# Gate tail of the PLE stage: gated tiles kept in PSUM, spare banks for the C22 block, per-half weight waits on the tensor engine, and a reordered Vector/Scalar schedule

A Trainium2 kernel in raw Bass, reviewed for correctness before it was run.

## The reference

~~~python
import jax, jax.numpy as jnp
from jax import lax
import numpy as np
D_MODEL = 1024
BATCH = 1
SEQ = 512
DEPTH = 1
D_PLE = 256
N_ATTN_HEADS = 8
HEAD_DIM = 64
D_ATTN = N_ATTN_HEADS * HEAD_DIM
N_GMLP_GROUPS = 8
GMLP_GROUP_DIM = 64
D_GMLP = N_GMLP_GROUPS * GMLP_GROUP_DIM
D_MIX = D_ATTN + D_GMLP
D_IN_PROJ = 3 * D_ATTN + 2 * D_GMLP
D_FF = 4 * D_MODEL
MOBA_BLOCK = 256
MOBA_TOPK = 3
Q_CHUNK = 128
GMLP_CHUNK = 128
ROPE_THETA = 500000.0
ROPE_DIM = HEAD_DIM // 4
NORM_EPS = 1e-6
NEG_INF = -1e30
kernel_name = "hymba_moba_gmlp_hybrid_layer"
def rms_norm(x, g):
    xf = x.astype(jnp.float32)
    y = xf * lax.rsqrt(jnp.mean(xf * xf, axis=-1, keepdims=True) + NORM_EPS)
    return (y * g.astype(jnp.float32)).astype(x.dtype)
def layer_norm(x, g, b):
    xf = x.astype(jnp.float32)
    mu = jnp.mean(xf, axis=-1, keepdims=True)
    xc = xf - mu
    var = jnp.mean(xc * xc, axis=-1, keepdims=True)
    y = xc * lax.rsqrt(var + NORM_EPS) * g.astype(jnp.float32) + b.astype(jnp.float32)
    return y.astype(x.dtype)
def partial_rope(x, pos):
    half = ROPE_DIM // 2
    inv_freq = ROPE_THETA ** (-jnp.arange(half, dtype=jnp.float32) / half)
    ang = pos.astype(jnp.float32)[:, None] * inv_freq[None, :]
    cos = jnp.cos(ang)[None, :, None, :]
    sin = jnp.sin(ang)[None, :, None, :]
    xr = x[..., :ROPE_DIM].astype(jnp.float32)
    x1, x2 = xr[..., :half], xr[..., half:]
    rot = jnp.concatenate([x1 * cos - x2 * sin, x2 * cos + x1 * sin], axis=-1)
    return jnp.concatenate([rot.astype(x.dtype), x[..., ROPE_DIM:]], axis=-1)
def moba_attention(q, k, v):
    B, S, H, Dh = q.shape
    nb = -(-S // MOBA_BLOCK)
    pad = nb * MOBA_BLOCK - S
    k_p = jnp.pad(k, ((0, 0), (0, pad), (0, 0), (0, 0)))
    v_p = jnp.pad(v, ((0, 0), (0, pad), (0, 0), (0, 0)))
    k_blk = k_p.reshape(B, nb, MOBA_BLOCK, H, Dh).transpose(0, 3, 1, 2, 4)
    v_blk = v_p.reshape(B, nb, MOBA_BLOCK, H, Dh).transpose(0, 3, 1, 2, 4)
    k_mean = jnp.mean(k_blk.astype(jnp.float32), axis=3)
    pos = jnp.arange(S)
    own_blk = pos // MOBA_BLOCK
    gate = jnp.einsum('bshd,bhnd->bhsn', q.astype(jnp.float32), k_mean)
    past = jnp.arange(nb)[None, :] < own_blk[:, None]
    gate = jnp.where(past[None, None], gate, NEG_INF)
    topk = min(MOBA_TOPK, nb)
    _, sel = lax.top_k(gate, topk)
    sel_valid = sel < own_blk[:, None]
    scale = HEAD_DIM ** -0.5
    n_qc = S // Q_CHUNK
    qs = q * scale
    q_c = qs.reshape(B, n_qc, Q_CHUNK, H, Dh).transpose(0, 1, 3, 2, 4).reshape(B * n_qc, H, Q_CHUNK, Dh)
    sel_c = sel.reshape(B, H, n_qc, Q_CHUNK, topk).transpose(0, 2, 1, 3, 4).reshape(B * n_qc, H, Q_CHUNK, topk)
    val_c = sel_valid.reshape(B, H, n_qc, Q_CHUNK, topk).transpose(0, 2, 1, 3, 4).reshape(B * n_qc, H, Q_CHUNK, topk)
    b_idx = jnp.repeat(jnp.arange(B, dtype=jnp.int32), n_qc)
    c_idx = jnp.tile(jnp.arange(n_qc, dtype=jnp.int32), B)
    h_ix = jnp.arange(H)[:, None, None]
    n_sel = topk * MOBA_BLOCK
    def query_block(args):
        b, c, qc, selc, validc = args
        kb = k_blk[b]
        vb = v_blk[b]
        k_sel = kb[h_ix, selc]
        v_sel = vb[h_ix, selc]
        s_sel = jnp.einsum('hqd,hqnld->hqnl', qc, k_sel).astype(jnp.float32)
        s_sel = jnp.where(validc[..., None], s_sel, NEG_INF).reshape(H, Q_CHUNK, n_sel)
        i = (c * Q_CHUNK) // MOBA_BLOCK
        k_own = kb[:, i]
        v_own = vb[:, i]
        q_pos = c * Q_CHUNK + jnp.arange(Q_CHUNK)
        k_pos = i * MOBA_BLOCK + jnp.arange(MOBA_BLOCK)
        s_own = jnp.einsum('hqd,hld->hql', qc, k_own).astype(jnp.float32)
        s_own = jnp.where(k_pos[None, None, :] <= q_pos[None, :, None], s_own, NEG_INF)
        probs = jax.nn.softmax(jnp.concatenate([s_sel, s_own], axis=-1), axis=-1).astype(v.dtype)
        p_sel = probs[..., :n_sel].reshape(H, Q_CHUNK, topk, MOBA_BLOCK)
        p_own = probs[..., n_sel:]
        return (jnp.einsum('hqnl,hqnld->hqd', p_sel, v_sel)
                + jnp.einsum('hql,hld->hqd', p_own, v_own))
    o = lax.map(query_block, (b_idx, c_idx, q_c, sel_c, val_c))
    return o.reshape(B, n_qc, H, Q_CHUNK, Dh).transpose(0, 1, 3, 2, 4).reshape(B, S, H * Dh)
def gmlp_spatial_gating(u, gv, ln_g, ln_b, w_s, b_s):
    B, S, _ = gv.shape
    vn = layer_norm(gv, ln_g, ln_b)
    nc = S // GMLP_CHUNK
    vc = vn.reshape(B, nc, GMLP_CHUNK, N_GMLP_GROUPS, GMLP_GROUP_DIM)
    causal = jnp.tril(jnp.ones((GMLP_CHUNK, GMLP_CHUNK), dtype=bool))
    w = jnp.where(causal[None], w_s, 0.0)
    mixed = jnp.einsum('gts,bcsgd->bctgd', w, vc) + b_s.T[None, None, :, :, None]
    return u * mixed.reshape(B, S, D_GMLP)
def setup_inputs(seed: int = 0) -> dict:
    key = jax.random.key(seed)
    ks = jax.random.split(key, 20)
    f32 = jnp.float32
    def nrm(k, shape, scale):
        return jax.random.normal(k, shape, f32) * scale
    def gain(k, shape):
        return 1.0 + 0.05 * jax.random.normal(k, shape, f32)
    return {
        "x": jax.random.normal(ks[0], (BATCH, SEQ, D_MODEL), f32),
        "p": jax.random.normal(ks[1], (DEPTH, BATCH, SEQ, D_PLE), f32),
        "mix_pre_g": gain(ks[2], (DEPTH, D_MODEL)),
        "w_in": nrm(ks[3], (DEPTH, D_MODEL, D_IN_PROJ), D_MODEL ** -0.5),
        "gmlp_ln_g": gain(ks[4], (DEPTH, D_GMLP)),
        "gmlp_ln_b": nrm(ks[5], (DEPTH, D_GMLP), 0.02),
        "w_s": nrm(ks[6], (DEPTH, N_GMLP_GROUPS, GMLP_CHUNK, GMLP_CHUNK), GMLP_CHUNK ** -0.5),
        "b_s": 1.0 + 0.1 * jax.random.normal(ks[7], (DEPTH, N_GMLP_GROUPS, GMLP_CHUNK), f32),
        "attn_out_g": gain(ks[8], (DEPTH, D_ATTN)),
        "gmlp_out_g": gain(ks[9], (DEPTH, D_GMLP)),
        "w_o": nrm(ks[10], (DEPTH, D_MIX, D_MODEL), D_MIX ** -0.5),
        "mix_post_g": gain(ks[11], (DEPTH, D_MODEL)),
        "mlp_pre_g": gain(ks[12], (DEPTH, D_MODEL)),
        "w_up": nrm(ks[13], (DEPTH, D_MODEL, D_FF), D_MODEL ** -0.5),
        "w_down": nrm(ks[14], (DEPTH, D_FF, D_MODEL), D_FF ** -0.5),
        "mlp_post_g": gain(ks[15], (DEPTH, D_MODEL)),
        "w_ple": nrm(ks[16], (DEPTH, D_PLE, D_MODEL), D_PLE ** -0.5),
        "w_ple_gate": nrm(ks[17], (DEPTH, D_MODEL, D_MODEL), D_MODEL ** -0.5),
        "b_ple_gate": nrm(ks[18], (DEPTH, D_MODEL), 0.02),
        "ple_post_g": gain(ks[19], (DEPTH, D_MODEL)),
    }
def reference(x, p, mix_pre_g, w_in, gmlp_ln_g, gmlp_ln_b, w_s, b_s, attn_out_g,
              gmlp_out_g, w_o, mix_post_g, mlp_pre_g, w_up, w_down, mlp_post_g,
              w_ple, w_ple_gate, b_ple_gate, ple_post_g):
    B, S, _ = x.shape
    pos = jnp.arange(S, dtype=jnp.int32)
    h = x
    for i in range(DEPTH):
        hn = rms_norm(h, mix_pre_g[i])
        proj = jnp.einsum('bsd,de->bse', hn, w_in[i])
        q, k, v, u, gv = jnp.split(
            proj, [D_ATTN, 2 * D_ATTN, 3 * D_ATTN, 3 * D_ATTN + D_GMLP], axis=-1)
        q = partial_rope(q.reshape(B, S, N_ATTN_HEADS, HEAD_DIM), pos)
        k = partial_rope(k.reshape(B, S, N_ATTN_HEADS, HEAD_DIM), pos)
        v = v.reshape(B, S, N_ATTN_HEADS, HEAD_DIM)
        attn_out = moba_attention(q, k, v)
        gmlp_out = gmlp_spatial_gating(jax.nn.gelu(u, approximate=False),
                                       jax.nn.gelu(gv, approximate=False),
                                       gmlp_ln_g[i], gmlp_ln_b[i], w_s[i], b_s[i])
        mixed = jnp.concatenate([rms_norm(attn_out, attn_out_g[i]),
                                 rms_norm(gmlp_out, gmlp_out_g[i])], axis=-1)
        h = h + rms_norm(jnp.einsum('bse,ed->bsd', mixed, w_o[i]), mix_post_g[i])
        hn = rms_norm(h, mlp_pre_g[i])
        ff = jnp.square(jax.nn.relu(jnp.einsum('bsd,df->bsf', hn, w_up[i])))
        h = h + rms_norm(jnp.einsum('bsf,fd->bsd', ff, w_down[i]), mlp_post_g[i])
        gate = jax.nn.sigmoid(jnp.einsum('bsd,de->bse', h, w_ple_gate[i]) + b_ple_gate[i])
        ple = jnp.einsum('bsp,pd->bsd', p[i], w_ple[i]) * gate
        h = h + rms_norm(ple, ple_post_g[i])
    return h
_drawn_inputs = setup_inputs
def setup_inputs(seed=0):
    import zlib
    import numpy as np
    out = dict(_drawn_inputs(seed))
    spreads = {}
    factors = {}
    for name, (base, spread) in spreads.items():
        noise = np.random.default_rng([zlib.crc32(name.encode()), seed]).standard_normal(out[name].shape)
        drawn = base * np.exp(spread * noise) if base else spread * noise
        out[name] = __import__('jax').numpy.asarray(drawn.astype(out[name].dtype))
    for name, factor in factors.items():
        out[name] = (out[name] * factor).astype(out[name].dtype)
    return out
~~~

## The kernel before

This version passed the check below.

Parts that the change does not touch are left out, as marked.

~~~python
from contextlib import ExitStack
import concourse.bass as bass
from concourse import mybir
F32 = mybir.dt.float32
F32R = mybir.dt.float32r
BF16 = mybir.dt.bfloat16
ALU = mybir.AluOpType
ACT = mybir.ActivationFunctionType
AXIS_X = mybir.AxisListType.X
P = 128
D = 1024
ROOT_D = 32
SEQ = 512
TT = SEQ // P
KD = D // P
W = 512
HALVES = D // W
HEADS, DH = 8, 64
PAIRS = HEADS // 2
GROUPS, GD = 8, 64
D_PLE = 256
KP = D_PLE // P
D_FF = 4 * D
CHUNKS = D_FF // D
HALF_ROPE = DH // 4 // 2
EPS = 1e-6
NEG = -1e30
KIB = 1024
SCALE = DH ** -0.5
G_GV, G_U, G_V, G_O0, G_O1, G_PLE = range(6)
SLAB_PLE = 5 * KD
SLAB_UP = SLAB_PLE + HALVES * KP
QK_PAIRS = KD
STREAM_UP = SLAB_UP // 2 + QK_PAIRS
STEPS = D_FF // W
LAST = STEPS - 1
SLAB_GATE = SLAB_UP
FIRST_PAIRS = KD // 2
GATE_11, GATE_21, GATE_T1, GATE_T2, GATE_T3, GATE_T4, GATE_22 = range(7)
GATE_SPLITS = (GATE_11, GATE_21, GATE_T1, GATE_T2, GATE_T3, GATE_T4, GATE_22)
GATE_SLOT = (1, 2, 0, 3, 1, 2, 0)
GATE_PRODUCTS = ((0, 0), (0, 1), (1, 0), (1, 1), (2, 0), (3, 0), (2, 1), (4, 0), (3, 1), (5, 0), (4, 1), (6, 0),
                 (5, 1), (6, 1))
GATE_CHAIN, GATE_P1, GATE_E = 2, 0, 4
H2_SPLIT = (0, 1, 2, 3, 5, 7)
GATE_LAST_PART = GATE_P1 + 1
OF_E, OF_S2, OF_S3, OF_S4 = range(4)
GATE_SUMS_SPLIT = ((OF_E, 0), (OF_S2, 0), (OF_E, 1), (OF_S3, 0), (OF_S2, 1), (OF_S3, 1), (OF_S4, 0), (OF_S4, 1))
GATE_SUMS = ((OF_E, 0), (OF_S2, 0), (OF_S3, 0), (OF_S4, 0), (OF_E, 1), (OF_S2, 1), (OF_S3, 1), (OF_S4, 1))
COPY_C11, COPY_E, COPY_CHAIN = range(3)
GATE_COPIES = ((COPY_C11, 0), (COPY_C11, 1), (COPY_E, 0), (COPY_CHAIN, 0), (COPY_E, 1), (COPY_CHAIN, 1))
def gate_split_at(block, part):
    return up_block(STEPS, 0) + 2 * GATE_SPLITS.index(block) + part + 1
def gate_at(i, j):
    return up_block(STEPS, 0) + GATE_PRODUCTS.index((i, j)) + 1
def gate_sum_at(which, j):
    return 4 + GATE_SUMS.index((which, j)) + 1
def gate_sum_split_at(which, j):
    return 4 + GATE_SUMS_SPLIT.index((which, j)) + 1
def gate_copy_at(which, j):
    return 3 * LAST + GATE_COPIES.index((which, j)) + 1
def gate_c22_at(j):
    return 3 * LAST + j + 1
def h2_split_at(i):
    return 2 * TT + H2_SPLIT.index(i) + 1
UP_SLOTS = 4
BLOCK_21, BLOCK_11, BLOCK_T1, BLOCK_T2, BLOCK_T3, BLOCK_22, BLOCK_T4 = range(7)
HALF_T = SEQ // 2
# ... lines 69 to 71 left out
PRODUCTS = 7
KEPT = 1
ADDS = 2 * (PRODUCTS - 1)
BANK_CHAIN, BANK_E, BANK_12, BANK_UP = 0, 2, 4, 6
BANK_OF_PRODUCT = (BANK_CHAIN, BANK_12, BANK_E, BANK_CHAIN, BANK_CHAIN, BANK_CHAIN, BANK_E)
BEGINS_BANK = (True, False, True, False, False, False, False)
T_RING, A_RING = 3, 3
# ... lines 79 to 85 left out
QK_BANK_SUM, QK_BANK_SIDE = 2, 0
QK_Q, QK_K = 0, 1
QK_ORDER = ((QK_Q, 0), (QK_Q, 1), (QK_K, 2), (QK_K, 3), (QK_K, 0), (QK_K, 1), (QK_Q, 2), (QK_Q, 3))
SPLIT_ORDER = (QK_11, QK_T1, QK_T2, QK_T3, QK_22, QK_T4)
# ... lines 90 to 92 left out
WARM_UP_MATMULS = 40
BANK_S, BANK_PT, BANK_O = 3, 5, 7
UNITS = [(0, (0, 1, 2, 3)), (1, (0, 1)), (1, (2, 3))] + [(qt, (pair,)) for qt in (2, 3) for pair in range(PAIRS)]
# ... lines 96 to 105 left out
LAST_BLOCKS, LAST_TILES = (1, 3, 0, 2), (2, 3, 0, 1)
# ... lines 107 to 138 left out
FIRST_RANGES = (range(0, 2), range(2, 4), range(4, KD))
X_PIECES = tuple((t, ks) for ks in FIRST_RANGES for t in range(TT))
FIRST_ORDER = (0, "x0", 1, "x1", "x2", "x3", 2, 3, "x4", "x5", "x6", "x7", 4, 5, "x8", 6, 7, "x9", "x10", "x11")
GATE_TILES = ((0, 0, W), (1, 0, W), (2, W, W), (2, 0, W), (3, W, W), (0, W, W), (3, 0, W),
              (1, W, W // 2), (1, W + W // 2, W // 2))
TOKENS_DONE = (2, 0, 3, 1)
LAST_GATED = len(GATE_TILES) - 1
# ... lines 146 to 149 left out
DRAINS = (0, 1, 4, 2, 3, 5, 6, 7, 16, 17, 18, 19)
EARLY_SPLITS = (KD, KD + 2, KD + 4, KD + 6)
def hymba_layer(nc, x, xT, pT, weights, columns, rope, ws, rows, out):
# ... lines 153 to 155 left out
    FILLED_FF = len(phase1)
    filled2 = {name: FILLED_FF + i + 1 for i, name in enumerate(tail)}
    with ExitStack() as ctx:
# ... lines 159 to 250 left out
        h_spill = nc.dram_tensor("h_spill", (P, TT, D), F32, kind="Internal").ap()
# ... lines 252 to 273 left out
        ple_spill = nc.dram_tensor("ple_spill", (P, TT, D), F32, kind="Internal").ap()
        def ple_of(t):
            return ple_late[t // 2][:, t % 2, :]
        psum = ctx.enter_context(nc.psum_tensor("psum", [P, 8, W], F32))
# ... lines 278 to 299 left out
        def sem(name):
            return ctx.enter_context(nc.semaphore(name))
# ... lines 302 to 410 left out
        FIRST_LAST = PRODUCTS * LAST
# ... lines 412 to 450 left out
        PLACE_OF_C = {C_11: (0, 0), C_22: (1, 1), C_12: (0, 1), C_21: (1, 0)}
# ... lines 452 to 461 left out
        def h2_block(token_half, k_half, j):
            return h2T[token_half][:, 4 * k_half:4 * k_half + 4, j * P:(j + 1) * P]
        def gate_act(place_, token_half, k_half, j):
            t = 2 * token_half + j
            return place_[:, 4 * k_half:4 * k_half + 4, t * P:(t + 1) * P]
        def gate_sum_source(which, j):
            return (gate_e[:, j], gate_s2[:, j], h2_block(1, 0, j), h2_block(0, 1, j))[which]
        PLACE_OF_GATE_SUM = {OF_E: (1, 0), OF_S2: (0, 0), OF_S3: (0, 1), OF_S4: (1, 0)}
        def gate_result(i):
            t, c0, width = GATE_TILES[i]
            if i == LAST_GATED:
                return psum[:, GATE_LAST_PART, 0:width]
            bank = (GATE_E if c0 else GATE_P1 if t < 2 else GATE_CHAIN) + t % 2
            return psum[:, bank, 0:width]
        def down_result(t):
            first = bank2["down", 2 * t]
            return psum[:, first:first + 2, :].rearrange("p a n -> p (a n)")
        block = ctx.enter_context(nc.Block())
        @block.vector
        def _(dve):
            nc.vector.memset(warm[:], 1.0).then_inc(warm_set, 1)
            count = [0]
            def drained_by_dve(instruction, name):
                instruction.then_inc(dve_drained, 1)
                count[0] += 1
                drained[name] = (dve_drained, count[0])
            def split_lo(gain, source, place_at):
# ... lines 489 to 492 left out
                else:
                    nc.vector.scalar_tensor_tensor(out=w_lo[:, place_at, :], in0=source, scalar=gain,
                                                   in1=high, op0=ALU.mult, op1=ALU.subtract
                                                   ).then_inc(slab_lo, 1)
            def split(slab):
# ... lines 498 to 592 left out
            def qk_sum(i):
# ... lines 594 to 608 left out
                nc.vector.scalar_tensor_tensor(out=target, in0=psum[:, bank + j, :], scalar=scale[:, t:t + 1],
                                               in1=target, op0=ALU.mult, op1=how).then_inc(qk_summed, 1)
            splits(EARLY_SPLITS[0])
            splits(EARLY_SPLITS[1])
            dve.wait_ge(xT_lo_done, len(X_PIECES))
            xs_sum(SUM_E, x_block(1, 0), x_block(1, 1), ALU.subtract, 1)
            xs_sum(SUM_S3, x_block(0, 0), x_block(1, 0), ALU.subtract, 2)
# ... lines 616 to 645 left out
            for t in range(TT):
                nc.vector.tensor_scalar(u[:, t, :], u[:, t, :], rstd_gm[:, t:t + 1], None,
                                        ALU.mult).then_inc(gm_scaled, 1)
            qkT_lo(0)
            qkT_lo(1)
# ... lines 651 to 699 left out
            def attn_columns(qt):
# ... lines 701 to 704 left out
                nc.vector.tensor_tensor(attn[:].rearrange("p (a q) -> p a q", a=PAIRS),
                                        psum[:, BANK_O, :].rearrange("p (a q) -> p a q", a=PAIRS),
                                        inverse_turned, ALU.mult).then_inc(attn_ready, 1)
            def attn_sum(qt):
                dve.wait_ge(at_squared, qt + 1)
# ... lines 710 to 718 left out
            def attn_scale(qt):
# ... lines 720 to 722 left out
                nc.vector.tensor_tensor(by_pair, by_pair, scale[:, None, :].to_broadcast([P, PAIRS, P]),
                                        ALU.mult).then_inc(at_scaled, 1)
            def attn_lo(qt):
                cut = slice(qt * P, (qt + 1) * P)
# ... lines 727 to 762 left out
            def block_split_lo(step, j):
                q = up_block(step, j)
                dve.wait_ge(block_hi, q + 1)
                nc.vector.tensor_tensor(up_lo[q % UP_SLOTS][:], block_source(step, j),
                                        up_hi[q % UP_SLOTS][:].bitcast(F32), ALU.subtract).then_inc(block_lo, 1)
            row_maxima(0)
            splits(G_O0 * KD + 2)
# ... lines 770 to 880 left out
            def c_sum(step, which):
                target = source = c_block(step, *PLACE_OF_C[which])
                j, copied, bank, how = {C_11: (BLOCK_11, 1, 0, ALU.add), C_22: (BLOCK_T3, 2, 0, ALU.subtract),
                                        C_12: (BLOCK_22, 3, 1, ALU.subtract)}[which]
                dve.wait_ge(c_copied, 3 * (step - 1) + copied)
                dve.wait_ge(up_filled, up_block(step, j) + 1)
                bank = up_bank(BANK_UP + bank)
                if which == C_12:
                    nc.vector.tensor_tensor(target, bank, c_copy[:], how).then_inc(c_summed, 1)
                else:
                    nc.vector.tensor_tensor(target, source, bank, how).then_inc(c_summed, 1)
            def t_split_lo(n):
                dve.wait_ge(t_hi_done, n + 1)
# ... lines 894 to 921 left out
            def add_product(n):
# ... lines 923 to 925 left out
                for j in range(2):
# ... lines 927 to 931 left out
                    if step == 0 and i == 3:
                        nc.vector.tensor_scalar(part, bank, -1.0, None, ALU.mult).then_inc(product_added, 1)
                    elif step == 0 and i in (0, 2, 5):
                        nc.vector.tensor_copy(part, bank).then_inc(product_added, 1)
# ... lines 936 to 1002 left out
            c_sum(LAST, C_12)
            def gate_split_lo(block, part):
                dve.wait_ge(block_hi, gate_split_at(block, part))
                high, low = gate_places(block)
                nc.vector.tensor_tensor(gate_half(low, part), gate_source(block, part),
                                        gate_half(high, part).bitcast(F32), ALU.subtract).then_inc(block_lo, 1)
            gate_split_lo(GATE_11, 0)
            last_a_lo(LAST_TILES[0])
# ... lines 1011 to 1018 left out
            def add_mlp(t):
# ... lines 1020 to 1022 left out
                nc.vector.scalar_tensor_tensor(out=acc[:, t, :], in0=acc[:, t, :] if t < 2 else down_result(t),
                                               scalar=rstd_dn[:, t:t + 1], in1=mlp_gain[:],
                                               op0=ALU.mult, op1=ALU.mult).then_inc(dn_normed, 1)
                dve.wait_ge(h_loaded[t], 16)
                dve.wait_ge(dn_normed, t + 1)
# ... lines 1028 to 1048 left out
                    dve.wait_ge(x_summed, gate_sum_at(OF_S2, j))
                    first, second, how = h2_block(0, 1, j), gate_s2[:, j], ALU.add
                nc.vector.tensor_tensor(gate_sum_source(which, j), first, second, how).then_inc(x_summed, 1)
            def h2_sum_split_lo(which, j):
                dve.wait_ge(sum_hi_done, gate_sum_split_at(which, j))
                token_half, k_half = PLACE_OF_GATE_SUM[which]
                nc.vector.tensor_tensor(gate_act(actT_lo, token_half, k_half, j), gate_sum_source(which, j),
                                        gate_act(actT_hi, token_half, k_half, j).bitcast(F32), ALU.subtract
                                        ).then_inc(sum_lo_done, 1)
            def gate_c22(j):
                dve.wait_ge(c_copied, gate_copy_at(COPY_E, j))
                dve.wait_ge(up_filled, gate_at(4, j))
                part = acc[:, 2 + j, W:2 * W]
                nc.vector.tensor_tensor(part, part, psum[:, GATE_CHAIN + j, :], ALU.subtract).then_inc(c_summed, 1)
            def gate_fold(j):
                dve.wait_ge(c_copied, gate_copy_at(COPY_CHAIN, j))
                if j == 0:
                    bank = psum[:, GATE_E, :]
                    nc.vector.tensor_tensor(bank, bank, acc[:, 0, W:2 * W], ALU.subtract).then_inc(gate_folded, 1)
                    return
                width, bank = width_of(LAST_GATED), psum[:, GATE_E + 1, :]
                dve.wait_ge(sig_done, 2)
                nc.vector.tensor_tensor(psum[:, GATE_LAST_PART, 0:width], bank[:, width:W],
                                        acc[:, 1, W + width:2 * W], ALU.subtract).then_inc(gate_folded, 1)
                nc.vector.tensor_tensor(bank[:, 0:width], bank[:, 0:width], acc[:, 1, W:W + width], ALU.subtract
                                        ).then_inc(gate_folded, 1)
            def gate_ple(i):
                t, c0, width = GATE_TILES[i]
                cut = slice(c0, c0 + width)
                dve.wait_ge(sig_done, i + 1)
                if i in (0, 2):
                    dve.wait_ge(ple_loaded[t // 2], 16)
                gated = acc[:, t, cut]
                nc.vector.tensor_tensor(gated, acc[:, t, cut], ple_of(t)[:, cut], ALU.mult).then_inc(pl_gated, 1)
            GAINED = tuple(range(len(GATE_TILES)))
            def gain_ple(i):
                if i == GAINED[0]:
                    dve.wait_ge(post_loaded, 48)
                t, c0, width = GATE_TILES[i]
                cut = slice(c0, c0 + width)
                dve.wait_ge(pl_gated, i + 1)
                gated = acc[:, t, cut]
                nc.vector.tensor_tensor(ple_of(t)[:, cut], gated, ple_gain[:, cut], ALU.mult
                                        ).then_inc(pl_gained, 1)
            def add_ple(i):
                t, c0, width = GATE_TILES[i]
                cut = slice(c0, c0 + width)
                dve.wait_ge(pl_rstd, TOKENS_DONE.index(t) + 1)
                dve.wait_ge(pl_gained, GAINED.index(i) + 1)
                nc.vector.scalar_tensor_tensor(out=h[:, t, cut], in0=ple_of(t)[:, cut],
                                               scalar=rstd_pl[:, t:t + 1], in1=h[:, t, cut],
                                               op0=ALU.mult, op1=ALU.add).then_inc(out_ready, 1)
            def tail_down(d):
                t, half = divmod(d, HALVES)
                part = acc[:, t, half * W:(half + 1) * W]
                if d == 0:
                    dve.wait_ge(product_added, ADDS * LAST)
# ... lines 1106 to 1109 left out
            tail_down(1)
            gate_split_lo(GATE_21, 1)
            tail_down(2)
            add_mlp(0)
            tail_down(3)
            gate_split_lo(GATE_T1, 0)
            gate_split_lo(GATE_T1, 1)
            add_mlp(1)
            h2_split_lo(0)
# ... lines 1119 to 1122 left out
            add_mlp(3)
            gate_split_lo(GATE_T2, 0)
            h2_sum(OF_E, 0)
            h2_sum(OF_S2, 0)
            h2_sum(OF_S3, 0)
            h2_sum_split_lo(OF_E, 0)
            gate_split_lo(GATE_T2, 1)
            h2_sum_split_lo(OF_S2, 0)
            h2_sum(OF_S4, 0)
            gate_split_lo(GATE_T3, 0)
            h2_split_lo(5)
            h2_sum(OF_E, 1)
            h2_sum(OF_S2, 1)
            h2_sum(OF_S3, 1)
            h2_sum_split_lo(OF_E, 1)
            gate_split_lo(GATE_T3, 1)
            h2_sum_split_lo(OF_S3, 0)
            h2_sum_split_lo(OF_S2, 1)
            h2_sum(OF_S4, 1)
            gate_ple(0)
            gate_ple(1)
            gate_split_lo(GATE_T4, 0)
            gain_ple(0)
            gate_split_lo(GATE_T4, 1)
            gate_fold(0)
            gain_ple(1)
            h2_sum_split_lo(OF_S3, 1)
            h2_sum_split_lo(OF_S4, 0)
            h2_split_lo(7)
            gate_c22(0)
            gate_split_lo(GATE_22, 0)
            gate_split_lo(GATE_22, 1)
            h2_sum_split_lo(OF_S4, 1)
            gate_ple(2)
            gate_fold(1)
            gain_ple(2)
            gate_ple(3)
            gain_ple(3)
            gate_c22(1)
            add_ple(2)
            add_ple(3)
            gate_ple(4)
            gain_ple(4)
            gate_ple(5)
            gain_ple(5)
            gate_ple(6)
            add_ple(0)
            add_ple(5)
            gain_ple(6)
            gate_ple(7)
            gate_ple(8)
            gain_ple(7)
            add_ple(4)
            add_ple(6)
            gain_ple(8)
            add_ple(1)
            add_ple(7)
            add_ple(8)
        @block.scalar
        def _(act):
            act.dma_start(cols[:], columns).then_inc(cols_loaded, 16)
            act.wait_ge(constants_set, 1)
            nc.scalar.activation(table_loaded, minus_half[:, 0:1], ACT.Copy)
            def split_hi(slab, gain, source, place_at):
                if gain is None:
                    nc.scalar.activation(w_hi[:, place_at, :], source, ACT.Copy).then_inc(slab_hi, 1)
                else:
# ... lines 1190 to 1208 left out
            squares = {}
            def square(source, sums, done, scale=1.0):
                if junk_written:
                    act.wait_ge(*junk_written[-1])
# ... lines 1213 to 1238 left out
            def proj_drain(n):
# ... lines 1240 to 1247 left out
                elif group == G_U:
                    if t == 0:
                        act.wait_ge(xT_lo_done, len(X_PIECES))
                    last = nc.scalar.activation(u[:, t, :], bank, ACT.Gelu, scale=rstd)
                else:
# ... lines 1253 to 1495 left out
            norm_h1(1)
            act.wait_ge(pv_done, len(UNITS))
            act.dma_start(pT_raw[:], pT).then_inc(pT_loaded, 16)
            square_out(2, 0)
# ... lines 1500 to 1526 left out
            def copy_c(step, copied):
# ... lines 1528 to 1531 left out
                if copied == 3 and step > 1:
                    act.wait_ge(c_summed, 3 * (step - 1))
                nc.scalar.activation(target, up_bank(BANK_UP + bank), ACT.Copy).then_inc(c_copied, 1)
            def relu_c(step, which):
                target = c_block(step, *PLACE_OF_C[which])
# ... lines 1537 to 1540 left out
                else:
                    act.wait_ge(c_summed, 3 * (step - 1) + which)
                nc.scalar.activation(target, source, ACT.Relu).then_inc(relu_done, 1)
                act.wait_ge(relu_done, 4 * step + which)
# ... lines 1545 to 1620 left out
            for step in range(LAST):
# ... lines 1622 to 1650 left out
                if up < LAST:
# ... lines 1652 to 1655 left out
                    block_split_hi(up + 1, BLOCK_11)
            def gate_split_hi(block, part):
                if block == GATE_11:
                    act.wait_ge(gate_y_loaded[part], first_load + 16)
# ... lines 1660 to 1672 left out
                else:
                    act.wait_ge(up_filled, gate_at({GATE_T3: 0, GATE_T4: 1, GATE_22: 2}[block], 1))
                nc.scalar.activation(gate_half(gate_places(block)[0], part), gate_source(block, part), ACT.Copy
                                     ).then_inc(block_hi, 1)
# ... lines 1677 to 1710 left out
            def h2_split_hi(i):
# ... lines 1712 to 1714 left out
                drained["h2T", i] = (hn_hi_done, h2_split_at(i))
            def h2_sum_split_hi(which, j):
                act.wait_ge(x_summed, gate_sum_at(which, j))
                if which == OF_S4:
# ... lines 1719 to 1726 left out
            def seed_chain(j):
                if j == 0:
                    act.wait_ge(bias_loaded, 16)
                act.wait_ge(product_added, adds_until(FIRST_LAST - 1) - 1 + j)
                nc.scalar.activation(psum[:, GATE_CHAIN + j, :], gate_bias_row[:, 0:W], ACT.Copy
                                     ).then_inc(gate_seeded, 1)
            def seed_e(j):
                if j == 0:
                    act.wait_ge(late_added, bias_sum_added)
                    act.wait_ge(dn_normed, 4)
                nc.scalar.activation(psum[:, GATE_E + j, :], gate_bias_row[:, W:2 * W], ACT.Copy
                                     ).then_inc(gate_seeded, 1)
            def gate_copy(which, j):
                product, target, bank = {COPY_C11: (0, psum[:, GATE_P1 + j, :], GATE_CHAIN),
                                         COPY_E: (2, acc[:, 2 + j, W:2 * W], GATE_E),
                                         COPY_CHAIN: (3, acc[:, j, W:2 * W], GATE_CHAIN)}[which]
                if which == COPY_C11:
                    act.wait_ge(dn_normed, 3)
                act.wait_ge(up_filled, gate_at(product, j))
                nc.scalar.activation(target, psum[:, bank + j, :], ACT.Copy).then_inc(c_copied, 1)
            def sigmoid(i):
                t, c0, width = GATE_TILES[i]
                z = acc[:, t, c0:c0 + width]
                j = t % 2
                if t >= 2 and c0:
                    act.wait_ge(c_summed, gate_c22_at(j))
                    nc.scalar.activation(z, z, ACT.Sigmoid).then_inc(sig_done, 1)
                else:
                    act.wait_ge(up_filled, gate_at(6 if c0 else 1 if t < 2 else 5, j) + (i == LAST_GATED))
                    nc.scalar.activation(z, gate_result(i), ACT.Sigmoid).then_inc(sig_done, 1)
            def square_ple(i):
                t, c0, width = GATE_TILES[i]
                act.wait_ge(pl_gated, i + 1)
                square(acc[:, t, c0:c0 + width], ss_pl[:, i:i + 1], pl_squared)
            seed_down(4)
            seed_down(5)
            gate_split_hi(GATE_21, 0)
            gate_split_hi(GATE_21, 1)
            seed_chain(0)
            seed_chain(1)
            square_down(0)
            seed_down(6)
            seed_down(7)
            gate_split_hi(GATE_T1, 0)
            gate_split_hi(GATE_T1, 1)
            square_down(1)
            square_down(2)
# ... lines 1774 to 1780 left out
            square_down(3)
            gate_split_hi(GATE_T2, 0)
            gate_copy(COPY_C11, 0)
            gate_copy(COPY_C11, 1)
            h2_copy_raw(4)
            h2_copy_raw(5)
            h2_split_hi(5)
            seed_e(0)
            seed_e(1)
            h2_sum_split_hi(OF_E, 0)
            gate_split_hi(GATE_T2, 1)
            h2_sum_split_hi(OF_S2, 0)
            gate_split_hi(GATE_T3, 0)
            h2_copy_raw(6)
            h2_copy_raw(7)
            h2_split_hi(7)
            gate_split_hi(GATE_T3, 1)
            h2_sum_split_hi(OF_E, 1)
            h2_sum_split_hi(OF_S3, 0)
            h2_sum_split_hi(OF_S2, 1)
            gate_copy(COPY_E, 0)
            sigmoid(0)
            sigmoid(1)
            gate_copy(COPY_CHAIN, 0)
            gate_split_hi(GATE_T4, 0)
            gate_split_hi(GATE_T4, 1)
            h2_sum_split_hi(OF_S3, 1)
            h2_sum_split_hi(OF_S4, 0)
            square_ple(0)
            square_ple(1)
            gate_copy(COPY_E, 1)
            gate_split_hi(GATE_22, 0)
            gate_split_hi(GATE_22, 1)
            h2_sum_split_hi(OF_S4, 1)
            sigmoid(2)
            gate_copy(COPY_CHAIN, 1)
            square_ple(2)
            sigmoid(3)
            square_ple(3)
            sigmoid(4)
            sigmoid(5)
            square_ple(4)
            square_ple(5)
            sigmoid(6)
            sigmoid(7)
            square_ple(6)
            sigmoid(8)
            square_ple(7)
            square_ple(8)
        @block.gpsimd
        def _(pool):
            done = [0]
            def after(instruction):
                done[0] += 1
# ... lines 1835 to 1848 left out
            def rstd(target, sums, n, ready, halves=None):
# ... lines 1850 to 1854 left out
                after(nc.gpsimd.tensor_scalar(tmp, sums, 1.0 / n, EPS, ALU.mult, ALU.add))
                nc.gpsimd.tensor_tensor(target, tmp, minus_half[:, 0:width], ALU.pow).then_inc(ready, 1)
                pool.wait_ge(ready, passed(ready))
            seen = {}
# ... lines 1859 to 1872 left out
            token_rstd(3)
            nc.gpsimd.tensor_scalar(neg_rstd_x, rstd_x, -1.0, None, ALU.mult).then_inc(x_rstd, 1)
            norm_rstd(2)
            norm_rstd(3)
# ... lines 1877 to 1961 left out
            def add_gate(block, part):
# ... lines 1963 to 1967 left out
                else:
                    before = {GATE_T1: GATE_11, GATE_T2: GATE_T1, GATE_T4: GATE_T2}[block]
                    pool.wait_ge(block_lo, gate_split_at(before, part))
                added = late_added if block == GATE_T3 else gate_y_added[part]
                nc.gpsimd.dma_start(gate_source(block, part), weights[gate_in_stream(pair)], accum_op=ALU.add
# ... lines 1973 to 1991 left out
            def partial_sum(i):
                t = GATE_TILES[i][0]
                partial = ple_partial[:, t:t + 1]
                before = partial if i != gate_tiles_of(t)[0] else D * EPS
                pool.wait_ge(pl_squared, i + 1)
                after(nc.gpsimd.tensor_scalar(partial, ss_pl[:, i:i + 1], before, None, ALU.add))
            def ple_rstd(t):
                last_tile = gate_tiles_of(t)[-1]
                pool.wait_ge(pl_squared, last_tile + 1)
                after(nc.gpsimd.tensor_scalar(ple_mean, ss_pl[:, last_tile:last_tile + 1], ple_partial[:, t:t + 1],
                                              1.0 / D, ALU.add, ALU.mult))
# ... lines 2003 to 2015 left out
        def _(sp):
# ... lines 2017 to 2052 left out
            def up_pairs(step, half):
                target = raw_of(step)[half]
                if step > 1:
                    j = BLOCK_22 if half else BLOCK_T4
                    sp.wait_ge(block_lo, up_block(step - 1, j) + 1)
                    sp.wait_ge(block_summed, 4 * (step - 1))
                for i in range(2):
                    sp.dma_start(target[:, 2 * i:2 * i + 2, :], weights[up_in_stream(step, 2 * half + i)]
                                 ).then_inc(up_raw_loaded[half], 16)
            def gate_y(part):
                if part == 0:
                    sp.wait_ge(block_lo, up_block(LAST, BLOCK_22) + 1)
                    sp.wait_ge(block_summed, 4 * LAST)
                sp.dma_start(gate_source(GATE_11, part), weights[gate_in_stream(part)]
                             ).then_inc(gate_y_loaded[part], 16)
            def gate_x(block, part):
                if block == GATE_21:
                    sp.wait_ge(block_lo, up_block(LAST, BLOCK_T4) + 1)
                    pair = 2 + part
                elif block == GATE_T3:
                    sp.wait_ge(block_lo, gate_split_at(GATE_21, part))
                    pair = 4 + part
                else:
                    sp.wait_ge(block_lo, gate_split_at(GATE_T3, part))
                    pair = 6 + part
                sp.dma_start(gate_source(block, part), weights[gate_in_stream(pair)]
# ... lines 2079 to 2084 left out
            def o_raw(step, i, rows, half):
# ... lines 2086 to 2089 left out
                sp.dma_start(raw_o[turn_o % 2][:], weights[down_in_stream(step, rows, half)]
                             ).then_inc(o_raw_loaded[turn_o % 2], 16)
            sp.wait_ge(pv_done, len(UNITS))
            up_pairs(0, 1)
            sp.wait_ge(slab_lo, SLAB_GATE)
# ... lines 2095 to 2104 left out
            o_raw(0, 0, 1, 0)
            sp.wait_ge(block_lo, UP_SLOTS)
            up_pairs(1, 0)
            o_raw(0, 1, 0, 1)
# ... lines 2109 to 2132 left out
            sp.dma_start(ple_late[0][:], ple_spill[:, 0:2, :]).then_inc(ple_loaded[0], 16)
            sp.dma_start(ple_gain[:], rows["gate"][:, 1, :]).then_inc(post_loaded, 16)
            gate_x(GATE_22, 0)
            gate_x(GATE_22, 1)
            sp.dma_start(ple_late[1][:], ple_spill[:, 2:4, :]).then_inc(ple_loaded[1], 16)
            order = (2, 3, 0, 5, 4, 6, 1, 7, 8)
            for n, i in enumerate(order):
                t, c0, width = GATE_TILES[i]
                sp.wait_ge(out_ready, n + 1)
                sp.dma_start(out[t * P:(t + 1) * P, c0:c0 + width], h[:, t, c0:c0 + width]
                             ).then_inc(stored, 16)
            sp.wait_ge(stored, 16 * len(order))
        @block.tensor
        def _(pe):
# ... lines 2147 to 2450 left out
            def up_tile(j):
# ... lines 2452 to 2458 left out
                for k in ks:
                    q = 2 * half + (k < 4)
                    pe.wait_ge(block_lo, q + 1)
                    mm = product(psum[:, bank, :], up_hi[q][:, k % 4, cut], up_lo[q][:, k % 4, cut], actT_hi[:, k, :],
                                 actT_lo[:, k, :], k == ks[0], k == ks[-1])
                mm.then_inc(up_filled, 1)
            def up_product(step, j):
                bank = BANK_UP + (j in (BLOCK_21, BLOCK_T1, BLOCK_22))
                begins = j in (BLOCK_21, BLOCK_11, BLOCK_T1)
                q = up_block(step, j)
                pe.wait_ge(block_lo, q + 1)
                if j == BLOCK_21:
                    pe.wait_ge(*((relu_done, 3) if step == 1 else (c_summed, 3 * (step - 1))))
                elif j == BLOCK_11:
                    pe.wait_ge(relu_done, 4 * step)
                elif j == BLOCK_T1:
                    pe.wait_ge(c_copied, 3 * (step - 1) + 1)
                elif j == BLOCK_T2:
                    pe.wait_ge(c_summed, 3 * (step - 1) + C_11)
                elif j == BLOCK_T3:
                    pe.wait_ge(c_copied, 3 * (step - 1) + 3)
                elif j == BLOCK_T4:
                    pe.wait_ge(c_summed, 3 * (step - 1) + C_22)
                sums = {BLOCK_T1: SUM_E, BLOCK_T2: SUM_S2, BLOCK_T3: SUM_S3, BLOCK_22: SUM_S4}
                if j in sums:
# ... lines 2484 to 2527 left out
            def down_tile(d, ks=LAST_TILES):
# ... lines 2529 to 2531 left out
                if ks[0] == LAST_TILES[0]:
                    if d == 1:
                        pe.wait_ge(relu_done, 4 * LAST + C_21)
                    elif d == 3:
                        pe.wait_ge(c_summed, 3 * LAST)
                    elif d > 3:
                        pe.wait_ge(down_seeded, d - 3)
# ... lines 2539 to 2544 left out
                        pe.wait_ge(a_lo_done, FIRST_LAST + in_last(LAST_TILES, k) + 1)
                    _, w_high, w_low = last_weights(i)
                    _, a_high, a_low = last_activations(k)
                    mm = product(bank, a_high[:, cut], a_low[:, cut], w_high[:, k % 2, :], w_low[:, k % 2, :],
                                 k == LAST_TILES[0] and t < 2 and not kept, k == LAST_TILES[-1], read_between=True)
                if ks[-1] == LAST_TILES[-1]:
                    mm.then_inc(filled, 1)
            def turn_h2(i):
                t, j = divmod(i, 2)
                pe.wait_ge(h2_ready, t + 1)
                turn(tail, bank2, ("h2T", i), h[:, t, j * W:(j + 1) * W])
            def gate_product(i, j, part=None):
                pe.wait_ge(block_lo, gate_split_at(i, 1))
                if i in (0, 1, 5):
                    token_half, k_half = {0: (0, 0), 1: (0, 1), 5: (1, 1)}[i]
                    pe.wait_ge(x_lo_done, h2_split_at(2 * (2 * token_half + j) + k_half))
                else:
                    which = {2: OF_E, 3: OF_S2, 4: OF_S3, 6: OF_S4}[i]
                    token_half, k_half = PLACE_OF_GATE_SUM[which]
                    pe.wait_ge(sum_lo_done, gate_sum_split_at(which, j))
                if i == 0:
                    pe.wait_ge(gate_seeded, j + 1)
                elif i == 1:
                    pe.wait_ge(c_copied, gate_copy_at(COPY_C11, j))
                elif i == 2:
                    pe.wait_ge(gate_seeded, 3 + j)
                elif i == 3:
                    pe.wait_ge(c_copied, gate_copy_at(COPY_C11, j))
                elif i == 4:
                    pe.wait_ge(c_copied, gate_copy_at(COPY_CHAIN, j))
                elif i == 5:
                    pe.wait_ge(c_summed, gate_c22_at(j))
                else:
                    pe.wait_ge(gate_folded, 3 if j else 1)
                x_high, x_low = (gate_act(place_, token_half, k_half, j) for place_ in (actT_hi, actT_lo))
                w_high, w_low = gate_places(i)
                out = psum[:, {1: GATE_P1, 2: GATE_E, 6: GATE_E}.get(i, GATE_CHAIN) + j, :]
                columns = slice(0, W)
                if part is not None:
                    width = width_of(LAST_GATED)
                    columns = slice(part * width, (part + 1) * width)
                    out = psum[:, (GATE_E + 1, GATE_LAST_PART)[part], 0:width]
                for k in range(4):
                    mm = product(out, x_high[:, k, :], x_low[:, k, :], w_high[:, k, columns], w_low[:, k, columns],
                                 False, k == 3, read_between=True)
                mm.then_inc(up_filled, 1)
            for d in (0, 2, 3, 1):
                down_tile(d, LAST_TILES[:2])
            for d in range(4):
                down_tile(d, LAST_TILES[2:])
            for d in (4, 5):
                down_tile(d)
            turn_h2(0)
            turn_h2(1)
            down_tile(6)
            down_tile(7, LAST_TILES[:2])
# ... lines 2601 to 2619 left out
def kernel(**inputs):
# ... lines 2621 to 2656 left out
    for name, value in arrays.items():
        fed[name + "_dram"] = _np.ascontiguousarray(value)
        aps[name] = nc.dram_tensor(name + "_dram", value.shape, _mybir.dt.float32, kind="ExternalInput").ap()
    out = nc.dram_tensor("out_dram", (SEQ, D), _mybir.dt.float32, kind="ExternalOutput").ap()
# ... lines 2661 to 2667 left out
~~~

## The change

The change shortens the last stage, where the Strassen-style gate products are passed through the sigmoid and multiplied by the PLE projection. Tiles 2 to 8 now take their sigmoid and PLE product in place in PSUM, with C22 placed in banks 6 and 7 instead of in `acc`. Each gate product starts once the first half of its weight block is split, and waits for the second half only at k = 2. The Scalar and Vector queues and the index tables `GATE_COPIES` and `GAINED` are reordered so that folds, C22 sums and splits reach the tensor engine sooner.

~~~diff
--- before.py
+++ after.py
@@ -40,16 +40,16 @@
 GATE_SPLITS = (GATE_11, GATE_21, GATE_T1, GATE_T2, GATE_T3, GATE_T4, GATE_22)
 GATE_SLOT = (1, 2, 0, 3, 1, 2, 0)
 GATE_PRODUCTS = ((0, 0), (0, 1), (1, 0), (1, 1), (2, 0), (3, 0), (2, 1), (4, 0), (3, 1), (5, 0), (4, 1), (6, 0),
                  (5, 1), (6, 1))
-GATE_CHAIN, GATE_P1, GATE_E = 2, 0, 4
+GATE_CHAIN, GATE_P1, GATE_E, GATE_C22 = 2, 0, 4, 6
 H2_SPLIT = (0, 1, 2, 3, 5, 7)
 GATE_LAST_PART = GATE_P1 + 1
 OF_E, OF_S2, OF_S3, OF_S4 = range(4)
 GATE_SUMS_SPLIT = ((OF_E, 0), (OF_S2, 0), (OF_E, 1), (OF_S3, 0), (OF_S2, 1), (OF_S3, 1), (OF_S4, 0), (OF_S4, 1))
 GATE_SUMS = ((OF_E, 0), (OF_S2, 0), (OF_S3, 0), (OF_S4, 0), (OF_E, 1), (OF_S2, 1), (OF_S3, 1), (OF_S4, 1))
 COPY_C11, COPY_E, COPY_CHAIN = range(3)
-GATE_COPIES = ((COPY_C11, 0), (COPY_C11, 1), (COPY_E, 0), (COPY_CHAIN, 0), (COPY_E, 1), (COPY_CHAIN, 1))
+GATE_COPIES = ((COPY_C11, 0), (COPY_C11, 1), (COPY_E, 0), (COPY_CHAIN, 0), (COPY_CHAIN, 1), (COPY_E, 1))
 def gate_split_at(block, part):
     return up_block(STEPS, 0) + 2 * GATE_SPLITS.index(block) + part + 1
 def gate_at(i, j):
     return up_block(STEPS, 0) + GATE_PRODUCTS.index((i, j)) + 1
@@ -470,10 +470,16 @@
         def gate_result(i):
             t, c0, width = GATE_TILES[i]
             if i == LAST_GATED:
                 return psum[:, GATE_LAST_PART, 0:width]
-            bank = (GATE_E if c0 else GATE_P1 if t < 2 else GATE_CHAIN) + t % 2
-            return psum[:, bank, 0:width]
+            if t < 2:
+                bank = GATE_E if c0 else GATE_P1
+            else:
+                bank = GATE_C22 if c0 else GATE_CHAIN
+            return psum[:, bank + t % 2, 0:width]
+        def gated_of(i):
+            t, c0, width = GATE_TILES[i]
+            return acc[:, t, 0:W] if i < 2 else gate_result(i)
         def down_result(t):
             first = bank2["down", 2 * t]
             return psum[:, first:first + 2, :].rearrange("p a n -> p (a n)")
         block = ctx.enter_context(nc.Block())
@@ -1057,12 +1063,12 @@
                                         ).then_inc(sum_lo_done, 1)
             def gate_c22(j):
                 dve.wait_ge(c_copied, gate_copy_at(COPY_E, j))
                 dve.wait_ge(up_filled, gate_at(4, j))
-                part = acc[:, 2 + j, W:2 * W]
-                nc.vector.tensor_tensor(part, part, psum[:, GATE_CHAIN + j, :], ALU.subtract).then_inc(c_summed, 1)
+                nc.vector.tensor_tensor(psum[:, GATE_C22 + j, :], acc[:, 2 + j, W:2 * W], psum[:, GATE_CHAIN + j, :],
+                                        ALU.subtract).then_inc(c_summed, 1)
             def gate_fold(j):
-                dve.wait_ge(c_copied, gate_copy_at(COPY_CHAIN, j))
+                dve.wait_ge(c_copied, max(gate_copy_at(COPY_CHAIN, j), gate_copy_at(COPY_E, j)))
                 if j == 0:
                     bank = psum[:, GATE_E, :]
                     nc.vector.tensor_tensor(bank, bank, acc[:, 0, W:2 * W], ALU.subtract).then_inc(gate_folded, 1)
                     return
@@ -1077,19 +1083,17 @@
                 cut = slice(c0, c0 + width)
                 dve.wait_ge(sig_done, i + 1)
                 if i in (0, 2):
                     dve.wait_ge(ple_loaded[t // 2], 16)
-                gated = acc[:, t, cut]
-                nc.vector.tensor_tensor(gated, acc[:, t, cut], ple_of(t)[:, cut], ALU.mult).then_inc(pl_gated, 1)
-            GAINED = tuple(range(len(GATE_TILES)))
+                nc.vector.tensor_tensor(gated_of(i), gated_of(i), ple_of(t)[:, cut], ALU.mult).then_inc(pl_gated, 1)
+            GAINED = (2, 0, 3, 4, 5, 1, 6, 7, 8)
             def gain_ple(i):
                 if i == GAINED[0]:
                     dve.wait_ge(post_loaded, 48)
                 t, c0, width = GATE_TILES[i]
                 cut = slice(c0, c0 + width)
                 dve.wait_ge(pl_gated, i + 1)
-                gated = acc[:, t, cut]
-                nc.vector.tensor_tensor(ple_of(t)[:, cut], gated, ple_gain[:, cut], ALU.mult
+                nc.vector.tensor_tensor(ple_of(t)[:, cut], gated_of(i), ple_gain[:, cut], ALU.mult
                                         ).then_inc(pl_gained, 1)
             def add_ple(i):
                 t, c0, width = GATE_TILES[i]
                 cut = slice(c0, c0 + width)
@@ -1139,43 +1143,43 @@
             h2_sum_split_lo(OF_S3, 0)
             h2_sum_split_lo(OF_S2, 1)
             h2_sum(OF_S4, 1)
             gate_ple(0)
-            gate_ple(1)
             gate_split_lo(GATE_T4, 0)
-            gain_ple(0)
             gate_split_lo(GATE_T4, 1)
-            gate_fold(0)
-            gain_ple(1)
+            gate_c22(0)
             h2_sum_split_lo(OF_S3, 1)
             h2_sum_split_lo(OF_S4, 0)
+            gate_split_lo(GATE_22, 0)
+            gate_ple(1)
+            gate_split_lo(GATE_22, 1)
+            gate_fold(0)
             h2_split_lo(7)
-            gate_c22(0)
-            gate_split_lo(GATE_22, 0)
-            gate_split_lo(GATE_22, 1)
+            gate_ple(2)
             h2_sum_split_lo(OF_S4, 1)
-            gate_ple(2)
+            gain_ple(2)
             gate_fold(1)
-            gain_ple(2)
+            gate_c22(1)
             gate_ple(3)
+            gain_ple(0)
+            gate_ple(4)
             gain_ple(3)
-            gate_c22(1)
             add_ple(2)
             add_ple(3)
-            gate_ple(4)
+            gate_ple(5)
             gain_ple(4)
-            gate_ple(5)
             gain_ple(5)
+            gain_ple(1)
             gate_ple(6)
             add_ple(0)
             add_ple(5)
+            gate_ple(7)
             gain_ple(6)
-            gate_ple(7)
             gate_ple(8)
             gain_ple(7)
+            gain_ple(8)
             add_ple(4)
             add_ple(6)
-            gain_ple(8)
             add_ple(1)
             add_ple(7)
             add_ple(8)
         @block.scalar
@@ -1745,20 +1749,18 @@
                 act.wait_ge(up_filled, gate_at(product, j))
                 nc.scalar.activation(target, psum[:, bank + j, :], ACT.Copy).then_inc(c_copied, 1)
             def sigmoid(i):
                 t, c0, width = GATE_TILES[i]
-                z = acc[:, t, c0:c0 + width]
                 j = t % 2
                 if t >= 2 and c0:
                     act.wait_ge(c_summed, gate_c22_at(j))
-                    nc.scalar.activation(z, z, ACT.Sigmoid).then_inc(sig_done, 1)
                 else:
                     act.wait_ge(up_filled, gate_at(6 if c0 else 1 if t < 2 else 5, j) + (i == LAST_GATED))
-                    nc.scalar.activation(z, gate_result(i), ACT.Sigmoid).then_inc(sig_done, 1)
+                nc.scalar.activation(gated_of(i), gate_result(i), ACT.Sigmoid).then_inc(sig_done, 1)
             def square_ple(i):
                 t, c0, width = GATE_TILES[i]
                 act.wait_ge(pl_gated, i + 1)
-                square(acc[:, t, c0:c0 + width], ss_pl[:, i:i + 1], pl_squared)
+                square(gated_of(i), ss_pl[:, i:i + 1], pl_squared)
             seed_down(4)
             seed_down(5)
             gate_split_hi(GATE_21, 0)
             gate_split_hi(GATE_21, 1)
@@ -1799,28 +1801,28 @@
             h2_sum_split_hi(OF_S3, 0)
             h2_sum_split_hi(OF_S2, 1)
             gate_copy(COPY_E, 0)
             sigmoid(0)
-            sigmoid(1)
             gate_copy(COPY_CHAIN, 0)
             gate_split_hi(GATE_T4, 0)
             gate_split_hi(GATE_T4, 1)
             h2_sum_split_hi(OF_S3, 1)
             h2_sum_split_hi(OF_S4, 0)
+            sigmoid(1)
+            gate_split_hi(GATE_22, 0)
+            sigmoid(2)
+            gate_split_hi(GATE_22, 1)
+            gate_copy(COPY_CHAIN, 1)
             square_ple(0)
+            h2_sum_split_hi(OF_S4, 1)
+            gate_copy(COPY_E, 1)
             square_ple(1)
-            gate_copy(COPY_E, 1)
-            gate_split_hi(GATE_22, 0)
-            gate_split_hi(GATE_22, 1)
-            h2_sum_split_hi(OF_S4, 1)
-            sigmoid(2)
-            gate_copy(COPY_CHAIN, 1)
             square_ple(2)
             sigmoid(3)
+            sigmoid(4)
             square_ple(3)
-            sigmoid(4)
+            square_ple(4)
             sigmoid(5)
-            square_ple(4)
             square_ple(5)
             sigmoid(6)
             sigmoid(7)
             square_ple(6)
@@ -2553,9 +2555,8 @@
                 t, j = divmod(i, 2)
                 pe.wait_ge(h2_ready, t + 1)
                 turn(tail, bank2, ("h2T", i), h[:, t, j * W:(j + 1) * W])
             def gate_product(i, j, part=None):
-                pe.wait_ge(block_lo, gate_split_at(i, 1))
                 if i in (0, 1, 5):
                     token_half, k_half = {0: (0, 0), 1: (0, 1), 5: (1, 1)}[i]
                     pe.wait_ge(x_lo_done, h2_split_at(2 * (2 * token_half + j) + k_half))
                 else:
@@ -2584,8 +2585,10 @@
                     width = width_of(LAST_GATED)
                     columns = slice(part * width, (part + 1) * width)
                     out = psum[:, (GATE_E + 1, GATE_LAST_PART)[part], 0:width]
                 for k in range(4):
+                    if k % 2 == 0:
+                        pe.wait_ge(block_lo, gate_split_at(i, k // 2))
                     mm = product(out, x_high[:, k, :], x_low[:, k, :], w_high[:, k, columns], w_low[:, k, columns],
                                  False, k == 3, read_between=True)
                 mm.then_inc(up_filled, 1)
             for d in (0, 2, 3, 1):
~~~

## The check

The check is the build for the chip, then a run in the instruction-level simulator with its race detector on. The run must end, and the outputs must be finite and agree with the reference within bounds. The ways it can end:

A. it passes
B. a data race: two accesses to the same memory (SBUF, PSUM or DRAM) that nothing orders, a PSUM bank conflict among them
C. a semaphore race: a wait that different increments can meet, or an increment or clear that is not ordered with a wait and can change what the wait sees
D. deadlock or hang: instructions wait on each other for ever, whether the build finds the cycle, the simulator stops, or the run times out
E. NaN or inf turns up in an output or on the way
F. wrong values: finite, but they differ from the reference by more than the check allows
G. a read of memory that was never written or still holds another tile's data, or an access out of bounds
H. the build refuses the kernel: no space, an operand or instruction that the hardware rules do not allow, or a check of the builder such as low-precision accumulation
I. the chip stops the program with an error

## The review, before the run

**Banks 6 and 7 (`GATE_C22`).** The visible waits place the earlier tenants. `gate_copy(COPY_C11, …)` waits `dn_normed` 3 and `seed_e` waits 4, so the down results sit in banks 0,1 and 4,5. Banks 2,3 are seeded early. The late h2 turns must therefore use banks 6 and 7.
- `gate_c22(0)` writes bank 6 after `dve.wait_ge(c_copied, gate_copy_at(COPY_E, j))`. On Scalar that copy follows `h2_copy_raw(6)`, `h2_copy_raw(7)` and `h2_split_hi(7)`, so the turned data has been drained.
- `h2_split_lo(7)` now runs after `gate_c22(0)`. This is safe if it reads the raw SBUF copy. `drained["h2T", i] = (hn_hi_done, …)` supports that, since the bank counts as free once the high split is done.

**Renumbered copies.** `GATE_COPIES` is now C11_0, C11_1, E0, CHAIN0, CHAIN1, E1, and the Scalar queue issues them in that order.
- P(4,1) waits for the fifth copy and `gate_c22(1)` for the sixth.
- `gate_fold(1)` would have been wrong with CHAIN1 alone, because E1 must leave bank 5 first. The new `max(...)` gives 6.
- `gate_fold(0)` still waits for 4, which covers E0.

**Bank 1.** `gate_fold(1)` overwrites it after `sig_done` 2. `gated_of(1)` is `acc[:, 1, 0:W]`, so tile 1 no longer needs the bank.

**Counters against issue order.**
- Gains are issued 2,0,3,4,5,1,6,7,8, equal to `GAINED`. The `post_loaded` wait moves to tile 2, the first gain.
- `gate_ple`, `sigmoid` and `square_ple` each run 0 to 8.
- Sum splits keep S3_1, S4_0, S4_1. Block splits keep T4 then 22.
- `add_ple` runs 2,3,0,5,4,6,1,7,8, equal to the store `order`. `add_ple(3)` needs three gains and has three. `add_ple(5)` needs five and has six.

**Half-block waits.** `pe.wait_ge(block_lo, gate_split_at(i, k // 2))` is right if a part is two k slabs. The pair streams, such as `target[:, 2 * i:2 * i + 2, :]`, indicate that layout. `up_filled` is still raised after the last k.

**Deadlock.**
- `sigmoid(2)` now precedes `gate_split_hi(GATE_22, 1)`. It needs only `gate_c22(0)`, which needs P(4,0) and E0. Both can finish before then.
- `gate_fold(1)` needs E1. Scalar reaches E1 after `square_ple(0)` and the S4_1 split, neither of which needs later Vector work.
- `gate_c22(1)` needs P(4,1), which needs CHAIN1 and S3_1 and is ahead of P(6,0) in the PE order.
- `add_ple(2)` needs `square_ple(3)`, behind `sigmoid(4)`, behind `gate_c22(1)`, which Vector issues earlier.
- No cycle was found.

**Operand rules and values.** Every Vector instruction has at most one PSUM tensor input, and all PSUM writes are fp32. No matmul follows in banks 6 and 7, so written-bits do not matter there. The arithmetic is unchanged.

**Least trusted place.** `square_ple(i)` on Scalar and `gain_ple(i)` on Vector both wait for `pl_gated` i+1. For i = 2 to 8 both then read the same PSUM bank, and nothing orders them, except for i = 4, where `gate_ple(5)`, ahead of `gain_ple(4)`, waits for `sigmoid(5)`, issued after `square_ple(4)`.

The Trainium skill's page on PSUM says two engines touching one bank and quadrant at once collide, reads against reads included. As a silicon hazard this is real, and a wait on `pl_squared` would close it.

No byte conflicts, because both accesses are reads and no write to the bank follows. An ordinary race detector passes that; a detector of unordered bank access would not.

The queue order also tends to separate the pairs in time. `gain_ple(3)` follows `gate_ple(4)` while Scalar does `square_ple(3)`, and `gain_ple(5)` follows `gain_ple(4)`. The remaining doubt is how strictly the simulator treats shared reads of a bank.

Chances: A 0.63, B 0.26, C 0.01, D 0.03, E 0.01, F 0.03, G 0.01, H 0.01, I 0.01.
Forecast: A

## The result

The version failed with a data race.

~~~text
PsumBankConflict: PSUM bank conflict (core 0): Activation READ(psum) and the earlier DVE READ(psum) both use PSUM bank 6, partitions 0-31, and nothing orders them: the earlier instruction is DVE instruction #617 and engine Activation is only synchronized with DVE instructions through #615. Two engines may not access one 2048-byte PSUM bank within the same 32-partition quadrant at the same time, reads included and whether or not their bytes overlap (here partitions 0-127 on DVE and 0-127 on Activation): the bank is one single-ported RAM per partition and the hardware does not arbitrate. On trn2 the NEFF runs to completion and NRT reports TRAINIUM_NC_ERROR_TYPE_PSUM_COLLISION (NRT_EXEC_COMPLETED_WITH_ERR, code 1004), a colliding read can return corrupted data and a colliding Activation or DVE write is mostly dropped; measured for every pairing of a PE write, an Activation read or write and a DVE read or write in one block, clean across quadrants and across banks. Order the two with a semaphore wait, or put them on different banks. (neuron-cc's scheduler fences such pairs, in a pass concourse does not run; Tile serializes the accesses to each PSUM bank.)
Prior Instruction I-1402 : DVE TensorTensor wait:S[pl_gated]>=3 out=[dt.float32@ple_late_b_147_set+512:[[2048, 128], [1, 512]]] in=[dt.float32@psum_set+3072:[[4096, 128], [1, 512]], dt.float32@ple_gain_145_set+512:[[1024, 128], [1, 512]]] op=AluOpType.mult  update:S[pl_gained]++1
Current Instruction I-2685 : ACT Activation wait:S[pl_squared]>=2 out=[dt.float32@junk_late_142_set:[[1024, 128], [1, 512]], dt.float32@stat_56_set+148:[[155, 128], [1, 1]]] in=[dt.float32@psum_set+3072:[[4096, 128], [1, 512]], 0, 1, 0] func=ActivationFunctionType.Square  update:S[pl_squared]++1
~~~

## The repair

A later version passed the same check. Against the failing version:

~~~diff
--- before.py
+++ after.py
@@ -1085,19 +1085,19 @@
                 if i in (0, 2):
                     dve.wait_ge(ple_loaded[t // 2], 16)
                 nc.vector.tensor_tensor(gated_of(i), gated_of(i), ple_of(t)[:, cut], ALU.mult).then_inc(pl_gated, 1)
             GAINED = (2, 0, 3, 4, 5, 1, 6, 7, 8)
             def gain_ple(i):
                 if i == GAINED[0]:
                     dve.wait_ge(post_loaded, 48)
                 t, c0, width = GATE_TILES[i]
                 cut = slice(c0, c0 + width)
-                dve.wait_ge(pl_gated, i + 1)
+                dve.wait_ge(pl_squared, i + 1)
                 nc.vector.tensor_tensor(ple_of(t)[:, cut], gated_of(i), ple_gain[:, cut], ALU.mult
                                         ).then_inc(pl_gained, 1)
             def add_ple(i):
                 t, c0, width = GATE_TILES[i]
                 cut = slice(c0, c0 + width)
                 dve.wait_ge(pl_rstd, TOKENS_DONE.index(t) + 1)
                 dve.wait_ge(pl_gained, GAINED.index(i) + 1)
                 nc.vector.scalar_tensor_tensor(out=h[:, t, cut], in0=ple_of(t)[:, cut],
                                                scalar=rstd_pl[:, t:t + 1], in1=h[:, t, cut],
@@ -1167,20 +1167,20 @@
             add_ple(3)
             gate_ple(5)
             gain_ple(4)
             gain_ple(5)
             gain_ple(1)
             gate_ple(6)
             add_ple(0)
             add_ple(5)
             gate_ple(7)
+            gate_ple(8)
             gain_ple(6)
-            gate_ple(8)
             gain_ple(7)
             gain_ple(8)
             add_ple(4)
             add_ple(6)
             add_ple(1)
             add_ple(7)
             add_ple(8)
         @block.scalar
         def _(act):
~~~

## Which parts matter

Each of these was run through the same check:

- only the part of the repair at lines 1094 to 1094 (from `dve.wait_ge(pl_gated, i + 1)`) of the failing version: passed the check
- only the part of the repair at lines 1176 to 1177 (from `gain_ple(6)`) of the failing version: failed with a data race, as before

## Why

The fault is that gated tiles 2 to 8 moved into PSUM while the waits on the two engines that read each tile put neither read behind the other.

Before the change, both `square_ple` and `gain_ple` read `acc[:, t, cut]` in SBUF, where two engines may read together. The change replaces that operand by `gated_of(i)`, which for i of 2 or more is `gate_result(i)`, a PSUM bank. The waits were left as they were:

- Scalar: `act.wait_ge(pl_gated, i + 1)`, then the Square of `gated_of(i)`.
- Vector: `dve.wait_ge(pl_gated, i + 1)`, then the multiplication of `gated_of(i)` by `ple_gain`.

Both reads are released by the same event, the increment of `gate_ple(i)`.

The message is this pair for i = 2. `GATE_TILES[2]` is `(2, W, W)`, so t = 2 and `c0` is non-zero. The bank is `GATE_C22` + 0 = 6, which is `psum_set+3072`, since 6 × 512 = 3072. The Vector instruction waits for `pl_gated` 3 and raises `pl_gained`, so it is `gain_ple(2)`. The Scalar instruction is the Square of the same bank raising `pl_squared`, so it is `square_ple(2)`.

Vector issues `gate_ple(2)`, `h2_sum_split_lo(OF_S4, 1)`, `gain_ple(2)`. Scalar is synchronized through #615 and the gain is #617. That fits #615 being `gate_ple(2)`, the instruction whose increment Scalar waits for. The split between them waits for `h2_sum_split_hi(OF_S4, 1)`, which Scalar issues before `gate_copy(COPY_E, 1)`, `square_ple(1)` and `square_ple(2)`. It therefore does not order the gain behind the square.

The other PSUM tiles have the same shape in banks 2, 7, 4, 3, 5 and 1. Queue order helps at most by accident. `gain_ple(4)` follows `gate_ple(5)`, which waits for `sigmoid(5)`, issued after `square_ple(4)`. The rest have no such cover: `gain_ple(3)`, for example, follows `gate_ple(4)`, but `sigmoid(4)` comes before `square_ple(3)`. The tool stopped at tile 2, so no run shows reports for the others.

The repair that matters is one line: `gain_ple` waits `dve.wait_ge(pl_squared, i + 1)`. `square_ple` runs in the order 0 to 8, so a count of i + 1 means that the square of tile i is done. That square itself waited for `pl_gated` i + 1, so the gain is still behind `gate_ple(i)`. This is a real order between the two reads, so it cures the fault for every tile. Tiles 0 and 1 lie in `acc` and did not need it. Run alone, this line passed.

Moving `gate_ple(8)` ahead of `gain_ple(6)` does not cure the fault. Alone, it failed with a data race as before. It probably keeps `gate_ple(8)` from queuing behind the gain's new wait, but no timing is shown.

## On a chip

Yes, if the two reads overlap in time: the Trainium skill's page on PSUM reports that a ScalarE read and a VectorE read of one bank and quadrant raise `PSUM_COLLISION`, status 1004, and that colliding reads mostly return wrong data. That could corrupt the sums of squares or the gained tile. Whether these two instructions would overlap on a chip is not shown by any run above.

## The review in hindsight

The review named the cause and the remedy, then chose another letter. It said of `square_ple(i)` and `gain_ple(i)` that "both then read the same PSUM bank, and nothing orders them", and that "a wait on `pl_squared` would close it". That wait is the line that passed alone.

What went wrong is the weight put on "No byte conflicts, because both accesses are reads and no write to the bank follows. An ordinary race detector passes that". That is right about bytes, and the review added that "a detector of unordered bank access would not", but its forecast bet, unchecked, on a detector that judges by bytes. The review had just cited the rule that reads of one bank collide too, and the check's own list names a PSUM bank conflict among the data races.

The comfort "The queue order also tends to separate the pairs in time" was also not an argument, since likely timing is not an order. Its two examples give no order when traced. `gate_ple(4)` waits for `sigmoid(4)`, which comes before `square_ple(3)`, so nothing holds `gain_ple(3)` behind that square, and `gain_ple(5)` following `gain_ple(4)` does not put it behind `square_ple(5)`. Tile 2, the first PSUM pair in the code, is not among the examples: only one Vector instruction stands between `gate_ple(2)` and `gain_ple(2)`.

The one-line repair passed with the rest of the change left in place, so nothing above contradicts the review's other findings.

## What to carry to other kernels

When an operand moves from SBUF to PSUM, list every pair of accesses by different engines to its bank again, reads against reads included. Two readers released by the same increment were harmless in SBUF here; in one PSUM bank and quadrant, with nothing else ordering them, they are a bank conflict. Chain them, letting the second reader wait for the first reader's completion, as `pl_squared` does here. A queue order that makes an overlap unlikely is not an order, and the check treats it as none.
